# A change to a kernel

A Trainium2 kernel in Tile. Each change is traced through the code before it is run; then its result is given, and at the end why.

## The inputs

From the reference program:

~~~python
D_MODEL = 1024
BATCH = 1
SEQ = 1024
DEPTH = 1
CHUNK = 64
N_PREV_CHUNKS = 8
BAND_CHUNKS = N_PREV_CHUNKS + 1
N_HEADS = 16
HEAD_DIM = 64
D_ATTN = N_HEADS * HEAD_DIM
D_CONV = D_MODEL
CONV_WIDTH = 3
MAX_REL = 256
D_FF = 4 * D_MODEL
N_BRANCHES = 2
EPS = 1e-6
NEG_INF = -1e30
kernel_name = "chunk_causal_hybrid_attn_shortconv_block"
_drawn_inputs = setup_inputs
def setup_inputs(seed: int = 0) -> dict:
    key = jax.random.key(seed)
    ks = jax.random.split(key, 20)
    f32 = jnp.float32
    d_in = 3 * D_ATTN + 3 * D_CONV
    return {
        "x": jax.random.normal(ks[0], (BATCH, SEQ, D_MODEL), f32),
        "norm1_g": 1.0 + 0.05 * jax.random.normal(ks[1], (D_MODEL,), f32),
        "w_in": jax.random.normal(ks[2], (D_MODEL, d_in), f32) * D_MODEL ** -0.5,
        "q_norm_g": 1.0 + 0.05 * jax.random.normal(ks[3], (HEAD_DIM,), f32),
        "k_norm_g": 1.0 + 0.05 * jax.random.normal(ks[4], (HEAD_DIM,), f32),
        "rel_bias": 0.5 * jax.random.normal(ks[5], (N_HEADS, 2 * MAX_REL + 1), f32),
        "conv_w": jax.random.normal(ks[6], (CONV_WIDTH, D_CONV), f32) * CONV_WIDTH ** -0.5,
        "conv_b": 0.02 * jax.random.normal(ks[7], (D_CONV,), f32),
        "w_attn_proj": jax.random.normal(ks[8], (D_ATTN, D_MODEL), f32) * D_ATTN ** -0.5,
        "w_conv_proj": jax.random.normal(ks[9], (D_CONV, D_MODEL), f32) * D_CONV ** -0.5,
        "w_gate": jax.random.normal(ks[10], (D_MODEL, N_BRANCHES * D_MODEL), f32) * D_MODEL ** -0.5,
        "b_gate": 0.02 * jax.random.normal(ks[11], (N_BRANCHES * D_MODEL,), f32),
        "w_out": jax.random.normal(ks[12], (D_MODEL, D_MODEL), f32) * D_MODEL ** -0.5,
        "norm2_g": 1.0 + 0.05 * jax.random.normal(ks[13], (D_MODEL,), f32),
        "w_up": jax.random.normal(ks[14], (D_MODEL, D_FF), f32) * D_MODEL ** -0.5,
        "w_down": jax.random.normal(ks[15], (D_FF, D_MODEL), f32) * D_FF ** -0.5,
    }
def setup_inputs(seed=0):
    import zlib
    import numpy as np
    out = dict(_drawn_inputs(seed))
    spreads = {}
    factors = {'q_norm_g': 8.0, 'k_norm_g': 8.0, 'conv_b': 5.523, 'b_gate': 8.0}
    for name, (base, spread) in spreads.items():
        noise = np.random.default_rng([zlib.crc32(name.encode()), seed]).standard_normal(out[name].shape)
        drawn = base * np.exp(spread * noise) if base else spread * noise
        out[name] = __import__('jax').numpy.asarray(drawn.astype(out[name].dtype))
    for name, factor in factors.items():
        out[name] = (out[name] * factor).astype(out[name].dtype)
    return out
~~~

## The kernel

This version passes the check below.

~~~python
from contextlib import ExitStack
import concourse.bass as bass
import concourse.tile as tile
from concourse import mybir
from concourse._compat import with_exitstack
from concourse.masks import make_identity
F32 = mybir.dt.float32
F32R = mybir.dt.float32r
AF = mybir.ActivationFunctionType
ALU = mybir.AluOpType
AX = mybir.AxisListType
PSUM = bass.MemoryType.PSUM
DRAM = bass.MemoryType.DRAM
P = 128
S = 1024
D = 1024
NH = 16
DH = 64
FF = 4096
NT = S // P
ND = D // P
HC = 512
EPS = 1e-6
NEG = -1e30
C_BG = 0
C_CW = 16
C_CB = 40
C_GQ = 48
C_GK = 49
C_G1 = 50
C_G2 = 58
NSV = 66
@with_exitstack
def block_kernel(ctx, tc, x, xt, wqkv, wcnv, wgate, wcp, wap, wout, wup, wdown,
                 biasw, svec, out):
    nc = tc.nc
    const = ctx.enter_context(tc.tile_pool(name="const", bufs=1))
    apool = ctx.enter_context(tc.tile_pool(name="apool", bufs=2))
    dram = ctx.enter_context(tc.tile_pool(name="dram", bufs=1, space=DRAM))
    psmm = ctx.enter_context(tc.tile_pool(name="psmm", bufs=2, space=PSUM))
    sv = const.tile([P, NSV], F32, name="sv")
    nc.sync.dma_start(sv[:], svec)
    ident = const.tile([P, P], F32, name="ident")
    make_identity(nc, ident)
    ones = const.tile([P, P], F32, name="ones")
    nc.gpsimd.memset(ones[:], 1.0)
    nhalf = const.tile([P, 4], F32, name="nhalf")
    nc.gpsimd.memset(nhalf[:], -0.5)
    gq8 = const.tile([P, 1], F32, name="gq8")
    nc.vector.tensor_scalar(gq8[:], sv[:, C_GQ:C_GQ + 1], DH ** -0.5, None, op0=ALU.mult)
    last = [None]
    def pin(ins):
        if last[0] is not None:
            tc.add_manual_dep(ins.ins, last[0].ins.name, mybir.DependencyInfo(
                mybir.DependencyClass.NoSync, mybir.DependencyReason.DATA), reason="order")
        last[0] = ins
    def matmul(ps, lhsT, rhs, start, stop):
        pin(nc.tensor.matmul(ps, lhsT, rhs, start=start, stop=stop))
    def transpose(o, i):
        pin(nc.tensor.transpose(o, i, ident[:]))
    def split(hi, lo, src, eng=None):
        return (nc.scalar.copy(hi, src),
                (eng or nc.vector).tensor_tensor(lo, src, hi.bitcast(F32), op=ALU.subtract))
    def gate(ins):
        tc.add_manual_dep(ins.ins, last[0].ins.name, mybir.DependencyInfo(
            mybir.DependencyClass.NoSync, mybir.DependencyReason.DATA), reason="order")
        return ins
    def fetch_w(src, shape, name, pool=None):
        raw = (pool or wp[0]).tile([P] + shape, F32, name=f"r_{name}", tag="raw",
                                   bufs=4 if pool else wp[2])
        nc.sync.dma_start(raw[:], src)
        return raw
    def split_w(raw, name, gated=False, eng=None):
        w = wp[0].tile([P, 2] + list(raw.shape[1:]), F32R, name=f"w_{name}", tag="w", bufs=wp[1])
        ins = split(w[:, 0], w[:, 1], raw[:], eng)
        if gated:
            for i in ins:
                gate(i)
        return w
    def load_w(src, shape, name):
        return split_w(fetch_w(src, shape, name), name)
    def load_t(src, name):
        return [load_w(src[u], [4, P], f"{name}_{u}") for u in range(2)]
    def rstd(y, t, v):
        nc.gpsimd.tensor_tensor(y, v, nhalf[:, :v.shape[1]], op=ALU.pow)
        nc.gpsimd.tensor_tensor(t, y, y, op=ALU.mult)
        nc.gpsimd.tensor_tensor(t, t, v, op=ALU.mult)
    turn = [0]
    banks = [(psmm, "mm")] * 2
    def bank(name):
        pool, tag = banks[turn[0] % len(banks)]
        turn[0] += 1
        return pool.tile([P, HC], F32, name=name, tag=tag)
    def t_stages(src, mov, evac, name, order=None):
        st = {}
        def load():
            st["w"] = load_t(src, name)
        def mm(c, kt):
            def go():
                if kt == 0:
                    st[c] = bank(f"ps_{name}_{c}")
                w = st["w"][kt // 4]
                for n, (i, j) in enumerate(((0, 0), (1, 0), (0, 1))):
                    matmul(st[c][:], w[:, i, kt % 4, :], mov[c][:, j, kt, :],
                           kt == 0 and n == 0, kt == ND - 1 and n == 2)
                if kt == ND - 1:
                    evac(c, st[c])
            return go
        return load, [[mm(c, kt) for kt in range(ND)] for c in range(2)]
    def t_layout(*a):
        load, halves = t_stages(*a)
        load()
        for h in halves:
            for f in h:
                f()
    def new_act(name):
        return [apool.tile([P, 2, ND, HC], F32R, name=f"{name}{c}", tag="act") for c in range(2)]
    hT = new_act("hT")
    rr = const.tile([P, 2, NT], F32, name="rr")
    rb = const.tile([P, S], F32, name="rb")
    att = ExitStack()
    a1 = att.enter_context(tc.tile_pool(name="a1", bufs=2))
    wp = (a1, 6, 2)
    attp = ExitStack()
    pst = attp.enter_context(tc.tile_pool(name="pst", bufs=3, space=PSUM))
    pss = attp.enter_context(tc.tile_pool(name="pss", bufs=1, space=PSUM))
    psv = attp.enter_context(tc.tile_pool(name="psv", bufs=1, space=PSUM))
    aoD = [[dram.tile([2, P, HC], F32, name=f"aoD{p}_{c}") for c in range(2)]
           for p in range(NH // 2)]
    gD = [dram.tile([P, S], F32, name=f"gD{t}") for t in range(16)]
    mcD = [dram.tile([P, S], F32, name=f"mcD{t}") for t in range(ND)]
    def row_tile(pool, st):
        xg = pool.tile([P, ND, P], F32, name=f"xt{st}", tag="xt", bufs=3)
        nc.sync.dma_start(xg[:], xt[st])
        nc.vector.tensor_tensor(xg[:], xg[:],
                                sv[:, C_G1:C_G1 + ND].unsqueeze(2).to_broadcast([P, ND, P]),
                                op=ALU.mult)
        so = (st % 4) * P
        h = hT[st // 4]
        split(h[:, 0, :, so:so + P], h[:, 1, :, so:so + P], xg[:])
    def row_scale(pool, sts):
        n, a = len(sts), sts[0]
        w = pool.tile([P, 4, 4], F32, name=f"rw{a}", tag="rw")
        ss, v, y, t = (w[:, i, :n] for i in range(4))
        for st in sts:
            xn = pool.tile([P, D], F32, name=f"xn{st}", tag="xn")
            nc.sync.dma_start(xn[:], x[st * P:(st + 1) * P, :])
            nc.scalar.activation(xn[:], xn[:], AF.Square, accum_out=w[:, 0, st - a:st - a + 1])
        nc.gpsimd.tensor_scalar(v, ss, 1.0 / D, EPS, op0=ALU.mult, op1=ALU.add)
        nc.gpsimd.tensor_scalar(rr[:, 1, a:a + n], v, EPS, None, op0=ALU.mult)
        rstd(y, t, v)
        nc.gpsimd.tensor_scalar(t, t, -0.5, 1.5, op0=ALU.mult, op1=ALU.add)
        nc.gpsimd.tensor_tensor(rr[:, 0, a:a + n], y, t, op=ALU.mult)
    PA = [slice(0, DH), slice(DH, P)]
    class Pair:
        pass
    def qkv_stages(p):
        c = Pair()
        c.ao = [None] * 2
        c.q2, c.k2, c.kk, c.qn = [None] * 2, [None] * 2, [None] * 2, [None] * 2
        c.raw, c.ws = [None] * 4, [None] * 4
        def fetch(u, pool=None):
            c.raw[u] = fetch_w(wqkv[p, u], [2, 384], f"q{p}_{u}", pool)
        def cut(u, gated=True):
            c.ws[u] = split_w(c.raw[u], f"q{p}_{u}", gated)
        def mm(st, dt):
            hf, s4 = st // 4, st % 4
            def go():
                if st == 0 and dt == 0:
                    c.vt = a1.tile([P, NT, 2, 2, DH], F32R, name=f"vt{p}", tag="vt")
                if s4 == 0 and dt == 0:
                    c.qn[hf] = a1.tile([P, 4, 2, P], F32, name=f"qn{p}_{hf}", tag="qn")
                if dt == 0:
                    c.ps = bank(f"psq{p}_{st}")
                def mms(kt, ps, first, end):
                    for i, j in ps:
                        matmul(c.ps[:, :384], hT[hf][:, i, kt, s4 * P:(s4 + 1) * P],
                               c.ws[kt // 2][:, j, kt % 2, :], first and (i, j) == (0, 0),
                               end and (i, j) == (1, 0))
                if p == 0 and st == 0:
                    mms(dt, ((0, 0), (0, 1)), dt == 0, False)
                    if dt == ND - 1:
                        for kt in range(ND):
                            mms(kt, ((1, 0),), False, kt == ND - 1)
                else:
                    mms(dt, ((0, 0), (0, 1), (1, 0)), dt == 0, dt == ND - 1)
                if dt == ND - 1:
                    evac(st, c.ps)
            return go
        def evac(st, ps):
            hf, s4 = st // 4, st % 4
            qk = ps[:, 0:256].rearrange("p (a b) -> p a b", a=4)
            sq = a1.tile([P, 4, DH], F32, name=f"sq{p}_{st}", tag="sq")
            w = a1.tile([P, 4, 4], F32, name=f"qw{p}_{st}", tag="qw")
            ss, v, y, t = (w[:, i, :] for i in range(4))
            nc.scalar.square(sq[:], qk)
            nc.vector.tensor_reduce(ss, sq[:], axis=AX.X, op=ALU.add)
            nc.gpsimd.tensor_scalar(v, ss, 1.0 / DH, rr[:, 1, st:st + 1], op0=ALU.mult, op1=ALU.add)
            rstd(y, t, v)
            nc.gpsimd.tensor_scalar(t, t, -0.5, 1.5, op0=ALU.mult, op1=ALU.add)
            nc.gpsimd.tensor_tensor(y, y, t, op=ALU.mult)
            pv = ps[:, 256:384].rearrange("p (h d) -> p h d", h=2)
            vh, vl = c.vt[:, st, :, 0, :], c.vt[:, st, :, 1, :]
            nc.scalar.activation(vh, pv, AF.Copy, scale=rr[:, 0, st:st + 1])
            nc.vector.scalar_tensor_tensor(vl, pv, rr[:, 0, st:st + 1], vh.bitcast(F32),
                                           op0=ALU.mult, op1=ALU.subtract)
            def normed():
                gate(nc.vector.tensor_tensor(
                    c.qn[hf][:, s4].rearrange("p a (h d) -> p (a h) d", h=2),
                    qk, y.unsqueeze(2).to_broadcast([P, 4, DH]), op=ALU.mult))
            later(QN[0], normed)
        def tr_q(hf):
            def go():
                tq = pst.tile([P, HC], F32, name=f"tq{p}_{hf}", tag="tp")
                for s4 in range(4):
                    transpose(tq[:, s4 * P:(s4 + 1) * P], c.qn[hf][:, s4, 0, :])
                hl = a1.tile([P, 2, HC], F32R, name=f"qh{p}_{hf}", tag="qh", bufs=1)
                nc.scalar.activation(hl[:, 0], tq[:], AF.Copy, scale=gq8[:])
                nc.vector.scalar_tensor_tensor(hl[:, 1], tq[:], gq8[:], hl[:, 0].bitcast(F32),
                                               op0=ALU.mult, op1=ALU.subtract)
                q2 = c.q2[hf] = a1.tile([P, 2, HC], F32R, name=f"q2{p}_{hf}", tag="q2", bufs=3)
                for h in range(2):
                    nc.sync.dma_start(q2[PA[h], h, :].bitcast(F32), hl[PA[h], 0].bitcast(F32))
                    nc.sync.dma_start(q2[PA[1 - h], h, :].bitcast(F32), hl[PA[h], 1].bitcast(F32))
            return go
        def tr_k(hf):
            def go():
                tk = pst.tile([P, HC], F32, name=f"tk{p}_{hf}", tag="tp")
                for s4 in range(4):
                    transpose(tk[:, s4 * P:(s4 + 1) * P], c.qn[hf][:, s4, 1, :])
                kh = a1.tile([P, HC], F32R, name=f"kh{p}_{hf}", tag="kh", bufs=1)
                kk = c.kk[hf] = a1.tile([P, HC], F32R, name=f"kk{p}_{hf}", tag="kk", bufs=3)
                gk = sv[:, C_GK:C_GK + 1]
                nc.scalar.activation(kh[:], tk[:], AF.Copy, scale=gk)
                nc.vector.scalar_tensor_tensor(kk[:], tk[:], gk, kh[:].bitcast(F32),
                                               op0=ALU.mult, op1=ALU.subtract)
                k2 = c.k2[hf] = a1.tile([P, 2, HC], F32R, name=f"k2{p}_{hf}", tag="k2", bufs=3)
                for h in range(2):
                    for o in range(2):
                        nc.sync.dma_start(k2[PA[o], h, :].bitcast(F32), kh[PA[h]].bitcast(F32))
            return go
        tiles = [[mm(st, dt) for dt in range(ND)] for st in range(NT)]
        return c, fetch, cut, tiles, [[tr_q(hf), tr_k(hf)] for hf in range(2)]
    def skip():
        pass
    biast = {}
    def load_bias(p, h):
        if p >= NH // 2:
            return
        bt = biast[p, h] = a2.tile([P, 5 * P], F32, name=f"b{p}_{h}", tag="bias")
        nc.sync.dma_start(bt[:], biasw[2 * p + h])
        nc.gpsimd.memset(bt[0:64, 576:640], NEG)
        nc.gpsimd.memset(bt[64:128, 0:64], NEG)
    def unit_stages(p, c, m, h):
        lo = slice(h * DH, h * DH + DH)
        pr = {}
        def scores(b):
            i = 2 * m + b
            k0, k1 = P * max(0, i - 4), P * (i + 1)
            w = k1 - k0
            qo = (i % 4) * P
            def go():
                sc = pss.tile([P, 2 * HC], F32, name=f"s{p}_{h}_{i}", tag="s")
                q = c.q2[i // 4][:, h, qo:qo + P]
                for f in range(2):
                    a, e = max(k0, f * HC), min(k1, (f + 1) * HC)
                    if a < e:
                        o = f * HC
                        matmul(sc[:, a:e], q, c.k2[f][:, h, a - o:e - o], True, False)
                        matmul(sc[:, a:e], q[lo], c.kk[f][lo, a - o:e - o], False, True)
                pt = a2.tile([P, 5 * P], F32, name=f"p{p}_{h}_{i}", tag="pr", bufs=4)
                sm = a2.tile([P, 3], F32, name=f"sm{p}_{h}_{i}", tag="sm", bufs=4)
                pw = pt[:, :w]
                nc.vector.tensor_tensor_reduce(pw, sc[:, k0:k1], biast[p, h][:, 5 * P - w:], -1.0,
                                               3e38, ALU.add, ALU.min, sm[:, 0:1])
                nc.scalar.activation(pw, pw, AF.Exp, bias=sm[:, 0:1], scale=-1.0,
                                     accum_out=sm[:, 1:2])
                nc.vector.reciprocal(sm[:, 2:3], sm[:, 1:2])
                nc.vector.tensor_scalar(pw, pw, sm[:, 2:3], None, op0=ALU.mult)
                pr[b] = (pt, k0)
                if i == NT - 1:
                    load_bias(p + 1, h)
            return go
        j0 = max(0, 2 * m - 4)
        items = [(j, (0, 1)) for j in range(max(0, 2 * m - 3), 2 * m + 1)]
        if 2 * m - 4 >= 0:
            items.append((2 * m - 4, (0,)))
        items.append((2 * m + 1, (1,)))
        groups, n = [[]], 0
        for it in items:
            if n + len(it[1]) > 4:
                groups.append([])
                n = 0
            groups[-1].append(it)
            n += len(it[1])
        st = {"n": 0}
        def tr(g):
            def go():
                tp = pst.tile([P, HC], F32, name=f"tp{p}_{h}_{m}_{g}", tag="tp")
                n = 0
                for j, bs in groups[g]:
                    for b in bs:
                        src, k0 = pr[b]
                        transpose(tp[:, n * P:(n + 1) * P], src[:, j * P - k0:(j + 1) * P - k0])
                        n += 1
                pt = st[g] = a2.tile([P, 2, HC], F32R, name=f"pt{p}_{h}_{m}_{g}", tag="pt", bufs=3)
                split(pt[:, 0, :n * P], pt[:, 1, :n * P], tp[:, :n * P])
            return go
        def pv(g):
            def go():
                if g == 0:
                    st["av"] = psv.tile([P, 2 * P], F32, name=f"av{p}_{h}_{m}", tag="av")
                av, n = st["av"], 0
                for j, bs in groups[g]:
                    for t in range(2):
                        matmul(av[:, bs[0] * P:(bs[-1] + 1) * P],
                               c.vt[:, j, h].rearrange("p t d -> p (t d)"),
                               st[g][:, t, n * P:(n + len(bs)) * P],
                               st["n"] == 0, st["n"] == 2 * len(items) - 1)
                        st["n"] += 1
                    n += len(bs)
                if g == len(groups) - 1:
                    if m % 2 == 0:
                        c.ao[h] = a2.tile([P, 4 * P], F32, name=f"ao{p}_{h}_{m}", tag="ao", bufs=2)
                    nc.scalar.copy(c.ao[h][:, (m % 2) * 2 * P:(m % 2 + 1) * 2 * P], av[:])
                    if m % 2:
                        for t in range(2):
                            nc.sync.dma_start(aoD[p][m // 2][t, lo, :],
                                                c.ao[h][t * DH:(t + 1) * DH, :])
            return go
        k = len(groups)
        ts = [tr(g) for g in range(k)] + [skip] * (3 - k)
        vs = [pv(g) for g in range(k)] + [skip] * (3 - k)
        return [scores(0), scores(1)], ts, vs
    now = [0]
    due = {}
    def later(n, f):
        due.setdefault(now[0] + n, []).append(f)
    def step():
        now[0] += 1
        for f in due.pop(now[0], []):
            f()
    def weave(main, fill):
        done = 0
        for n, f in enumerate(main):
            f()
            upto = len(fill) * (n + 1) // len(main)
            for g in fill[done:upto]:
                g()
            done = upto
            step()
    def plan_weights(fetch, cut):
        for n, u, f in ((18, 0, fetch), (18, 1, fetch), (28, 0, cut), (36, 1, cut),
                        (38, 2, fetch), (38, 3, fetch), (W2, 2, cut), (W3, 3, cut)):
            later(n, lambda f=f, u=u: f(u))
    W2, W3 = 60, 62
    QN = [7]
    pairs = [qkv_stages(p) for p in range(NH // 2)]
    cur, fetch, cut, tiles, trs = pairs[0]
    with tc.tile_pool(name="ln1", bufs=2) as ln1:
        row_tile(ln1, 0)
        for u in range(4):
            fetch(u, ln1)
        for u in range(4):
            cut(u, False)
        row_tile(ln1, 1)
        row_scale(ln1, [0])
        row_tile(ln1, 2)
        row_scale(ln1, [1, 2])
        plan_weights(*pairs[1][1:3])
        for st in range(NT):
            for n, f in enumerate(tiles[st]):
                f()
                if n == 0:
                    if st + 3 < NT:
                        row_tile(ln1, st + 3)
                    if st in (1, 3, 5):
                        row_scale(ln1, list(range(st + 2, min(st + 4, NT))))
                step()
            if st == 4:
                for f in trs[0]:
                    f()
        QN[0] = 5
    dg = [None]
    def diag(st):
        def go():
            if st == 0:
                dg[0] = a1.tile([P, NT, P], F32, name="dg", tag="qh", bufs=1)
            gate(nc.vector.tensor_scalar(dg[0][:, st, :], ident[:], rr[:, 0, st:st + 1], None,
                                         op0=ALU.mult))
        return go
    def spread_rows(c):
        def go():
            ps = bank(f"rb{c}")
            for s4 in range(4):
                matmul(ps[:, s4 * P:(s4 + 1) * P], ones[:], dg[0][:, 4 * c + s4, :], True, True)
            nc.scalar.copy(rb[:, c * HC:(c + 1) * HC], ps[:])
        return go
    att2 = ExitStack()
    a2 = att2.enter_context(tc.tile_pool(name="a2", bufs=2, side="right"))
    for h in range(2):
        load_bias(0, h)
    def gate_stages(t):
        def ev(c, ps):
            g = a1.tile([P, HC], F32, name=f"gp{t}_{c}", tag="sq")
            nc.vector.tensor_tensor(g[:], ps[:], rb[:, c * HC:(c + 1) * HC], op=ALU.mult)
            nc.sync.dma_start(gD[t][:, c * HC:(c + 1) * HC], g[:])
        load, halves = t_stages(wgate[t], hT, ev, f"g{t}")
        halves[0][0] = (lambda f: lambda: (load(), f()))(halves[0][0])
        return halves[0] + halves[1]
    prev = None
    NG = 4
    for p in range(NH // 2):
        nxt = None
        if p + 1 < NH // 2:
            nxt, fetch, cut, tiles, ntrs = pairs[p + 1]
            if p + 2 < NH // 2:
                plan_weights(*pairs[p + 2][1:3])
            fl = sum(tiles, [])
            fill = (fl[:10] + trs[1][:1] + fl[10:14] + trs[1][1:] + fl[14:42] + ntrs[0][:1]
                    + fl[42:46] + ntrs[0][1:] + fl[46:])
            if p == 0:
                n = fill.index(fl[47])
                fill[n:n] = [diag(st) for st in range(NT)]
                n = fill.index(fl[56])
                fill[n:n] = [spread_rows(0)]
                fill += [spread_rows(1)]
        else:
            gs = sum([gate_stages(t) for t in range(NG)], [])
            fill = gs[:10] + trs[1][:1] + gs[10:14] + trs[1][1:] + gs[14:]
            ntrs = None
        main = []
        for m in range(4):
            for h in range(2):
                u = unit_stages(p, cur, m, h)
                if prev is not None:
                    t, v = prev[1], prev[2]
                    main += [u[0][0], t[0], t[1], u[0][1], t[2], v[0], v[1], v[2]]
                else:
                    main += [u[0][0], skip, skip, u[0][1]] + [skip] * 4
                prev = u
        if nxt is None:
            t, v = prev[1], prev[2]
            main += [t[0], t[1], v[0], t[2], v[1], v[2]]
        weave(main, fill)
        cur, trs = nxt, ntrs
    att2.close()
    attp.close()
    wpool = ctx.enter_context(tc.tile_pool(name="wpool", bufs=2, side="right"))
    psx = ctx.enter_context(tc.tile_pool(name="psx", bufs=6, space=PSUM))
    banks = [(psx, "x")] * 3 + [(psmm, "mm")] + [(psx, "x")] * 3 + [(psmm, "mm")]
    for t in range(NG, 16):
        if t == NG + 2:
            wp = (wpool, 7, 2)
        for f in gate_stages(t):
            f()
    att.close()
    acc = [[None] * 2 for _ in range(ND)]
    with tc.tile_pool(name="bpool", bufs=2) as bpool:
        yc = [bpool.tile([P, 2, ND, HC], F32R, name=f"yc{c}", tag="b") for c in range(2)]
        with tc.tile_pool(name="cv", bufs=1) as cv:
            rb2 = cv.tile([P, S], F32, name="rb2")
            nc.vector.tensor_tensor(rb2[:], rb[:], rb[:], op=ALU.mult)
            for t in range(ND):
                cs = cv.tile([P, S], F32, name=f"cs{t}", tag="cs")
                u = cv.tile([P, S + 2], F32, name=f"u{t}", tag="u")
                y = cv.tile([P, S], F32, name=f"y{t}", tag="y")
                def ev_c(c, ps):
                    cc = slice(c * HC, (c + 1) * HC)
                    nc.vector.tensor_tensor(cs[:, cc], ps[:], rb2[:, cc], op=ALU.mult)
                def ev_x(c, ps):
                    nc.vector.tensor_tensor(u[:, 2 + c * HC:2 + (c + 1) * HC], ps[:],
                                            cs[:, c * HC:(c + 1) * HC], op=ALU.mult)
                def ev_b(c, ps):
                    yy = y[:, c * HC:(c + 1) * HC]
                    nc.vector.tensor_tensor(yy, ps[:], yy, op=ALU.mult)
                    split(yc[c][:, 0, t, :], yc[c][:, 1, t, :], yy)
                t_layout(wcnv[1, t], hT, ev_c, f"c{t}")
                nc.gpsimd.memset(u[:, 0:2], 0.0)
                t_layout(wcnv[2, t], hT, ev_x, f"x{t}")
                cw = [sv[:, C_CW + 8 * j + t:C_CW + 8 * j + t + 1] for j in range(3)]
                nc.vector.tensor_scalar(y[:], u[:, 2:], cw[2], sv[:, C_CB + t:C_CB + t + 1],
                                        op0=ALU.mult, op1=ALU.add)
                for j in (1, 0):
                    nc.vector.scalar_tensor_tensor(y[:], u[:, j:j + S], cw[j], y[:],
                                                   op0=ALU.mult, op1=ALU.add)
                nc.vector.tensor_tensor(y[:], y[:], rb[:], op=ALU.mult)
                t_layout(wcnv[0, t], hT, ev_b, f"b{t}")
        aoT = new_act("aoT")
        with tc.tile_pool(name="mg", bufs=2) as mg:
            for p in range(NH // 2):
                for c in range(2):
                    a = mg.tile([P, 2, HC], F32, name=f"a{p}_{c}", tag="a")
                    nc.sync.dma_start(a[:], aoD[p][c].rearrange("t q s -> q t s"))
                    nc.vector.tensor_tensor(a[:, 0], a[:, 0], a[:, 1], op=ALU.add)
                    split(aoT[c][:, 0, p, :], aoT[c][:, 1, p, :], a[:, 0])
            def gate_of(t, c):
                g = mg.tile([P, HC], F32, name=f"gl{t}_{c}", tag="gl")
                nc.sync.dma_start(g[:], gD[t][:, c * HC:(c + 1) * HC])
                nc.scalar.activation(g[:], g[:], AF.Sigmoid, bias=sv[:, C_BG + t:C_BG + t + 1])
                return g
            for t in range(ND):
                def ev(c, ps, t=t):
                    g = gate_of(ND + t, c)
                    nc.vector.tensor_tensor(g[:], ps[:], g[:], op=ALU.mult)
                    nc.sync.dma_start(mcD[t][:, c * HC:(c + 1) * HC], g[:])
                t_layout(wcp[t], yc, ev, f"cp{t}")
            mT = [bpool.tile([P, 2, ND, HC], F32R, name=f"mT{c}", tag="b") for c in range(2)]
            for t in range(ND):
                def ev(c, ps, t=t):
                    g = gate_of(t, c)
                    mc = mg.tile([P, HC], F32, name=f"mc{t}_{c}", tag="mc")
                    nc.sync.dma_start(mc[:], mcD[t][:, c * HC:(c + 1) * HC])
                    nc.vector.tensor_tensor(g[:], ps[:], g[:], op=ALU.mult)
                    nc.vector.tensor_tensor(g[:], g[:], mc[:], op=ALU.add)
                    split(mT[c][:, 0, t, :], mT[c][:, 1, t, :], g[:])
                t_layout(wap[t], aoT, ev, f"ap{t}")
        h2T = new_act("h2T")
        apl = ctx.enter_context(tc.tile_pool(name="apl", bufs=1, side="right"))
        rb2 = rb
        ssq = [apl.tile([P, HC], F32, name=f"ssq{c}") for c in range(2)]
        for t in range(ND):
            def ev(c, ps, t=t):
                a = acc[t][c] = apl.tile([P, HC], F32, name=f"acc{t}_{c}")
                nc.sync.dma_start(a.rearrange("p (s q) -> p s q", s=4),
                                    xt[4 * c:4 * c + 4, :, t, :].rearrange("s p q -> p s q"))
                nc.vector.tensor_tensor(a[:], ps[:], a[:], op=ALU.add)
                g2 = sv[:, C_G2 + t:C_G2 + t + 1]
                hi = h2T[c][:, 0, t, :]
                nc.scalar.activation(hi, a[:], AF.Copy, scale=g2)
                nc.vector.scalar_tensor_tensor(h2T[c][:, 1, t, :], a[:], g2, hi.bitcast(F32),
                                               op0=ALU.mult, op1=ALU.subtract)
                if t == 0:
                    nc.scalar.square(ssq[c][:], a[:])
                else:
                    sq = apl.tile([P, HC], F32, name=f"sq{t}_{c}", tag="sq2")
                    nc.scalar.square(sq[:], a[:])
                    nc.vector.tensor_tensor(ssq[c][:], ssq[c][:], sq[:], op=ALU.add)
            t_layout(wout[t], mT, ev, f"o{t}")
    def mean_square(c):
        ps = bank(f"ss2_{c}")
        cc = slice(c * HC, (c + 1) * HC)
        matmul(ps[:], ones[:], ssq[c][:], True, True)
        nc.vector.tensor_scalar(rb2[:, cc], ps[:], 1.0 / D, EPS, op0=ALU.mult, op1=ALU.add)
        nc.vector.reciprocal(rb2[:, cc], rb2[:, cc])
    with tc.tile_pool(name="mlp", bufs=2) as mlp:
        NK = FF // 256
        def up(k):
            ut = mlp.tile([P, 2, 2, S], F32R, name=f"ut{k}", tag="ut")
            def ev(f):
                def go(c, ps):
                    q = mlp.tile([P, HC], F32, name=f"rq{k}_{f}_{c}", tag="rq")
                    cc = slice(c * HC, (c + 1) * HC)
                    nc.vector.scalar_tensor_tensor(q[:], ps[:], 0.0, rb2[:, cc],
                                                   op0=ALU.max, op1=ALU.mult)
                    nc.vector.tensor_tensor(q[:], ps[:], q[:], op=ALU.mult)
                    split(ut[:, 0, f, cc], ut[:, 1, f, cc], q[:])
                return go
            s = [t_stages(wup[2 * k + f], h2T, ev(f), f"u{k}_{f}") for f in range(2)]
            for f in range(2):
                s[f][0]()
            for c in range(2):
                for f in range(2):
                    for n, g in enumerate(s[f][1][c]):
                        g()
                        if k == 0 and c == 0 and n == 3:
                            mean_square(f)
            return ut
        def down(k, ut):
            wd = [[load_w(wdown[2 * k + f, n], [4, P], f"d{k}_{f}_{n}") for f in range(2)]
                  for n in range(2)]
            for t in range(ND):
                for c in range(2):
                    ps = bank(f"pd{k}_{t}_{c}")
                    cc = slice(c * HC, (c + 1) * HC)
                    m = 0
                    for f in range(2):
                        for i, j in ((0, 0), (1, 0), (0, 1)):
                            matmul(ps[:], wd[t // 4][f][:, i, t % 4, :], ut[:, j, f, cc],
                                   m == 0, m == 5)
                            m += 1
                    a = acc[t][c]
                    nc.vector.tensor_tensor(a[:], ps[:], a[:], op=ALU.add)
                    if k == NK - 1:
                        nc.sync.dma_start(out[t * P:(t + 1) * P, cc], a[:])
        ut = up(0)
        for k in range(NK):
            nxt = up(k + 1) if k + 1 < NK else None
            down(k, ut)
            ut = nxt
def _layout(inputs):
    import numpy as np
    g = {k: np.asarray(v) for k, v in inputs.items()}
    c = np.ascontiguousarray
    w_in = g["w_in"]
    w = w_in[:, :3072].reshape(4, 2, P, 3, 8, P).transpose(4, 0, 2, 1, 3, 5)
    wqkv = c(w).reshape(8, 4, P, 2, 384)
    def units(a):
        n = a.shape[1] // P
        return c(a.reshape(2, 4, P, n, P).transpose(3, 0, 2, 1, 4))
    wcnv = np.stack([units(w_in[:, 3072 + 1024 * i:4096 + 1024 * i]) for i in range(3)])
    wdown = c(g["w_down"].reshape(32, P, 2, 4, P).transpose(0, 2, 1, 3, 4))
    xt = c(g["x"][0].reshape(8, P, 8, P).transpose(0, 3, 2, 1))
    idx = np.clip(np.arange(P)[:, None] - np.arange(5 * P)[None, :] + 512, -256, 256) + 256
    biasw = c(g["rel_bias"][:, idx])
    sv = np.concatenate([
        g["b_gate"].reshape(16, P).T,
        g["conv_w"].reshape(24, P).T,
        g["conv_b"].reshape(8, P).T,
        np.tile(g["q_norm_g"], 2)[:, None],
        np.tile(g["k_norm_g"], 2)[:, None],
        g["norm1_g"].reshape(8, P).T,
        g["norm2_g"].reshape(8, P).T], axis=1)
    return {
        "x": c(g["x"][0]), "xt": xt, "wqkv": wqkv, "wcnv": c(wcnv), "wgate": units(g["w_gate"]),
        "wcp": units(g["w_conv_proj"]), "wap": units(g["w_attn_proj"]),
        "wout": units(g["w_out"]), "wup": units(g["w_up"]), "wdown": wdown,
        "biasw": biasw, "svec": c(sv),
    }
def kernel(**inputs):
    import concourse.bacc as _bacc
    from concourse.bass_utils import run_bass_kernel_spmd as _run
    nc = _bacc.Bacc("TRN2", target_bir_lowering=False, num_devices=1)
    arrays, args = {}, []
    for name, a in _layout(inputs).items():
        arrays[f"in_{name}_dram"] = a
        args.append(nc.dram_tensor(f"in_{name}_dram", a.shape, mybir.dt.from_np(a.dtype),
                                   kind="ExternalInput").ap())
    args.append(nc.dram_tensor("out_0_dram", (D, S), F32, kind="ExternalOutput").ap())
    with tile.TileContext(nc) as tc:
        block_kernel(tc, *args)
    r = _run(nc, [arrays], core_ids=[0])
    import numpy as np
    return np.ascontiguousarray(r.results[0]["out_0_dram"].T)[None]
~~~

## The check

Each version is built for the chip and then run in the instruction-level simulator with its race detector on. The run must end, and the outputs must be finite and agree with the reference within bounds. A version can fail by a data race, a semaphore race, a deadlock, NaN or inf, wrong values, a read of memory that it has not written, or a refusal by the build. The simulator fills memory that was never written with NaN and refuses most reads of bytes that still belong to an earlier tile. Tile gives a tile its slot at its first write; tiles of one tag take their slots in the order in which the code first writes them, while other ready work may be reordered; a deadlock over slots is found when the kernel is built. The race detector takes semaphore waits and drains, with what follows from them, as order. Queue order serves between TensorE's matmuls and transposes, except in the row-tile case below; on another engine it does not order a compute instruction's write after an earlier compute instruction's read, whatever the distance. It also counts as data races, when nothing orders them, two engines on one PSUM bank and 32-partition quadrant, reads included; two matmuls from different row tiles of one tiling mode into one bank and quadrant; and two Pool instructions in which different Q7 cores both read or both write the same 16 partitions, the cores being counted from each operand's start partition. A wait on an engine's compute instruction covers its earlier compute instructions. Most reads of SBUF or PSUM bytes last written under another tensor's name are refused, padding included.

## Change 1, to the kernel above

~~~diff
--- before.py
+++ after.py
@@ -39,7 +39,7 @@
     dram = ctx.enter_context(tc.tile_pool(name="dram", bufs=1, space=DRAM))
     psmm = ctx.enter_context(tc.tile_pool(name="psmm", bufs=2, space=PSUM))
     sv = const.tile([P, NSV], F32, name="sv")
-    nc.sync.dma_start(sv[:], svec)
+    nc.scalar.dma_start(sv[:], svec)
     ident = const.tile([P, P], F32, name="ident")
     make_identity(nc, ident)
     ones = const.tile([P, P], F32, name="ones")
@@ -67,7 +67,7 @@
         return ins
     def fetch_w(src, shape, name, pool=None):
         raw = (pool or wp[0]).tile([P] + shape, F32, name=f"r_{name}", tag="raw",
-                                   bufs=4 if pool else wp[2])
+                                   bufs=2 if pool else wp[2])
         nc.sync.dma_start(raw[:], src)
         return raw
     def split_w(raw, name, gated=False, eng=None):
@@ -129,15 +129,19 @@
            for p in range(NH // 2)]
     gD = [dram.tile([P, S], F32, name=f"gD{t}") for t in range(16)]
     mcD = [dram.tile([P, S], F32, name=f"mcD{t}") for t in range(ND)]
-    def row_tile(pool, st):
-        xg = pool.tile([P, ND, P], F32, name=f"xt{st}", tag="xt", bufs=3)
-        nc.sync.dma_start(xg[:], xt[st])
-        nc.vector.tensor_tensor(xg[:], xg[:],
-                                sv[:, C_G1:C_G1 + ND].unsqueeze(2).to_broadcast([P, ND, P]),
-                                op=ALU.mult)
+    XB = 4
+    def row_tile(pool, st, parts=1):
+        xg = pool.tile([P, ND, P], F32, name=f"xt{st}", tag="xt", bufs=XB)
         so = (st % 4) * P
         h = hT[st // 4]
-        split(h[:, 0, :, so:so + P], h[:, 1, :, so:so + P], xg[:])
+        n = ND // parts
+        ks = [slice(i * n, (i + 1) * n) for i in range(parts)]
+        for k in ks:
+            nc.sync.dma_start(xg[:, k], xt[st, :, k])
+        for k in ks:
+            g = sv[:, C_G1:C_G1 + ND][:, k].unsqueeze(2).to_broadcast([P, n, P])
+            nc.vector.tensor_tensor(xg[:, k], xg[:, k], g, op=ALU.mult)
+            split(h[:, 0, k, so:so + P], h[:, 1, k, so:so + P], xg[:, k])
     def row_scale(pool, sts):
         n, a = len(sts), sts[0]
         w = pool.tile([P, 4, 4], F32, name=f"rw{a}", tag="rw")
@@ -358,22 +362,24 @@
     pairs = [qkv_stages(p) for p in range(NH // 2)]
     cur, fetch, cut, tiles, trs = pairs[0]
     with tc.tile_pool(name="ln1", bufs=2) as ln1:
-        row_tile(ln1, 0)
+        row_tile(ln1, 0, 2)
         for u in range(4):
-            fetch(u, ln1)
+            fetch(u, ln1 if u < 2 else None)
         for u in range(4):
             cut(u, False)
         row_tile(ln1, 1)
         row_scale(ln1, [0])
         row_tile(ln1, 2)
+        row_tile(ln1, 3)
         row_scale(ln1, [1, 2])
         plan_weights(*pairs[1][1:3])
+        banks = [(psmm, "mm")] * 2 + [(pst, "tp")] * 2
         for st in range(NT):
             for n, f in enumerate(tiles[st]):
                 f()
                 if n == 0:
-                    if st + 3 < NT:
-                        row_tile(ln1, st + 3)
+                    if st + 4 < NT:
+                        row_tile(ln1, st + 4)
                     if st in (1, 3, 5):
                         row_scale(ln1, list(range(st + 2, min(st + 4, NT))))
                 step()
@@ -381,6 +387,7 @@
                 for f in trs[0]:
                     f()
         QN[0] = 5
+        banks = [(psmm, "mm")] * 2
     dg = [None]
     def diag(st):
         def go():
@@ -391,7 +398,7 @@
         return go
     def spread_rows(c):
         def go():
-            ps = bank(f"rb{c}")
+            ps = pst.tile([P, HC], F32, name=f"rb{c}", tag="tp")
             for s4 in range(4):
                 matmul(ps[:, s4 * P:(s4 + 1) * P], ones[:], dg[0][:, 4 * c + s4, :], True, True)
             nc.scalar.copy(rb[:, c * HC:(c + 1) * HC], ps[:])
@@ -420,11 +427,10 @@
             fill = (fl[:10] + trs[1][:1] + fl[10:14] + trs[1][1:] + fl[14:42] + ntrs[0][:1]
                     + fl[42:46] + ntrs[0][1:] + fl[46:])
             if p == 0:
-                n = fill.index(fl[47])
-                fill[n:n] = [diag(st) for st in range(NT)]
-                n = fill.index(fl[56])
-                fill[n:n] = [spread_rows(0)]
-                fill += [spread_rows(1)]
+                for st in range(NT):
+                    fill.insert(fill.index(fl[47 + st]), diag(st))
+                fill.insert(fill.index(fl[58]), spread_rows(0))
+                fill.append(spread_rows(1))
         else:
             gs = sum([gate_stages(t) for t in range(NG)], [])
             fill = gs[:10] + trs[1][:1] + gs[10:14] + trs[1][1:] + gs[14:]
~~~

### Trace

1. Hunks in order.
 - `sv` load moves from `nc.sync` to `nc.scalar`.
 - `fetch_w`: tag `raw` in a passed pool goes from 4 slots to 2.
 - `row_tile`: tag `xt` goes from 3 to 4 slots; the load, the multiply and the split are cut into `parts` slices of the ND axis.
 - ln1 block: row 0 uses `parts=2`; fetches 2 and 3 use `a1`; row 3 is loaded before the loop and the lookahead becomes `st + 4`; `banks` alternates two `mm` and two `tp` entries, and is restored afterwards.
 - `spread_rows`: takes its tile from `pst`, tag `tp`, instead of `bank`.
 - p == 0 fill: the eight `diag` calls are spread before `fl[47]`..`fl[54]`, `spread_rows(0)` moves to before `fl[58]`, and `spread_rows(1)` stays last.

2. `nc.scalar.dma_start(sv[:], svec)`. The Trainium skill states that a DMA from ACT is HWDGE like one from SP; there is no cast, transpose or PSUM operand. Readers (`gq8`, the `C_G1` multiply) read the tile `sv`, so Tile derives a completion wait. The skill also warns that two DMAs sharing one semaphore can satisfy each other's wait; here Tile generates every wait, and the diff adds no hand-written one. Closed.

3. `raw` slots. Units 0 and 1 take the two `ln1` slots. Units 2 and 3 take `wp[0]`=`a1`, `bufs=wp[2]`=2. All four `cut(u, False)` follow and are ungated, so each raw is read right after. The next `a1` raws are pair 1's units 0 and 1 at step 18; they need the release of pair 0's raws 2 and 3, whose readers were traced before step 0. Pair 1's units 2 and 3 at step 38 need cuts at steps 28 and 36. Every release precedes the new first write in code order, so no slot cycle. `w`: 4 of 6 slots for pair 0, two more at steps 28 and 36. The cut at 60 needs pair 0's unit 0, last read at st 7, dt 1 (step 58); the cut at 62 needs unit 1, last read at dt 3 (step 60). Closed.

4. Space. `raw` is 2*384*4 = 3072 bytes per slot, so ln1 loses 6144 bytes. `xt` is 8*128*4 = 4096 bytes, one slot more. ln1 shrinks by 2048 bytes per partition. The `a1` tag `raw` already existed at two slots of the same size. No growth.

5. `row_tile` indices. `xt` is [8,128,8,128]; `xt[st, :, k]` with `k`=slice(0,4) gives [128,4,128], matching `xg[:, k]`. `sv[:, 50:58][:, k]` is an AP sliced again, as `q[lo]` already is, giving [128,4], then broadcast to [128,4,128]. Slices 0:4 and 4:8 cover all 8; with `parts=1`, n = 8 and `ks` is one full slice. Could a half be multiplied before its load? The multiply reads exactly the bytes its DMA writes, under the same tile, so Tile's read-after-write dependency holds it. `split` writes `h[:, 0, k, so:so + P]` and `h[:, 1, ...]`, the same union as before. ACT's copy feeds VectorE's subtract through `hi`. Closed.

6. Row coverage and order. Rows 0 to 3 precede the loop; st = 0..3 load rows 4..7. Tile st reads `hT[st//4]` columns `s4`. Row 4 is traced in st 0 and read in st 4; row 7 in st 3 and read in st 7. The fifth `xt` tile reuses a slot whose readers (multiply and split of row 0) were traced earlier. `row_scale` covers [0], [1,2], [3,4], [5,6], [7] as before: rr for st 3 is written in st 1. Closed.

7. `bank` in ln1. `turn` starts at 0, so st 0,1 use `mm`, 2,3 use `tp`, 4,5 `mm`, 6,7 `tp`. Can the longer-lived `psq` tiles starve `tp`'s three slots? `evac` runs with now = 8*st+7 and `later(7)`, so `normed` (the last reader) is traced at step 8*st+14.
 - psq2 frees at step 30, psq3 at 38.
 - After st 4 (step 40), `tq0_0` takes the third slot and `tk0_0` takes psq2's.
 - psq6 first written after step 48: psq3 is free since 38.
 - psq7 after step 56: `tq0_0` was read at once.
 For `mm`, psq4 at step 32 needs psq0, free at 14. psq5 at 40 needs psq1, free at 22. `normed` is gated on `last[0]`, always an earlier matmul. All first writes are pinned TensorE instructions in code order, and each slot's last reader is traced before the next first write, so no cycle forms.

8. Handover. `QN[0] = 5` is set after psq7's evac, so psq7 is normed at step 70. In weave p = 0, fill holds 64+2+2+8+2 = 78 against main 64. `trs[1][0]` has index 10, reached at n = 9 (78*10//64 = 12; for n = 8 it is 10), after 73 steps. So qn for st 7 exists. Its `tp` slot can come from `tk0_0` or psq6 (free at 62). Restored `banks` gives `mm`; psq4 and psq5 freed at 46 and 54. Closed.

9. Bank contents. A `tp` tile is [P, 512] fp32, one bank. `psq` writes 0:384 and reads 0:256 and 256:384. `start` is true only on the group's first matmul. No second group opens in a live `psq` tile's bank, so the clearing of the whole bank's bits described by the Trainium skill harms nothing. ACT and VectorE reads of one bank fall under Tile's same-bank tracking within a tensor.

10. `spread_rows` on `tp`. Four `True, True` matmuls fill columns 0:512, then `nc.scalar.copy` reads all. Each later `start` clears bits, not data, and nothing accumulates further. The tile has its only reader immediately after, so `tr` tiles in `main` can follow.

11. `dg` has tag `qh`, one slot. Does another `qh` tile come between? `ntrs[0][0]` (a `tr_q`) sits before `fl[42]`; `diag(0)` before `fl[47]` allocates `dg`; the next `tr_q` is in weave p = 1. `spread_rows(1)` ends weave p = 0, so `dg`'s last read precedes it. `spread_rows(0)` reads 0..3, written before `fl[47..50]`; `spread_rows(1)` reads 4..7, written by `fl[54]`. `diag` reads `rr[:, 0, st]`, complete in ln1. `fill.index` finds distinct closures. Closed by `fill.insert(fill.index(fl[58]), spread_rows(0))`.

12. Does spreading the diags disturb `mm` slots? In p = 0, psq(st+2)'s first matmul comes at least 9 fills after psq(st)'s evac, at 1.22 fills a step: about 7 steps, above QN = 5. The extra interleaved calls only lengthen this. `fl[63]` stays at index 76, so its `normed` timing is unchanged. Closed.

13. `turn` is now two lower later. With the eight-entry list, each tile is evacuated directly after its last matmul; only `mean_square` nests, giving two live tiles, and even two on `mm` fit its two slots. Closed.

14. Weighing: no fault found. The riskiest new access is `psq` in `tp`, shared with `tq`/`tk`; it is closed by `later(QN[0], normed)` landing at steps 30 and 38, before the tiles that need those slots. The residual doubt is in the scheduler's handling of the second DMA queue. The forecast is a pass.

Verdict before the run: it passes the check (chance of passing: 90 in 100).

### Result

The version passed the check.

## Why change 1 passed

A near version deadlocked:

~~~text
DeadlockException: Deadlock detected!
Tile r_q3_0_1608 (needed by I-1609, InstDMACopy from kernel.py::71) is waiting for a slot of tag 'raw' of pool 'a1' (bufs=2); all of that tag's slots are held by r_q2_2_1053, r_q2_3_1055.
Tile b1_1_1326 (needed by I-1327, InstDMACopy from kernel.py::255) is waiting for a slot of tag 'bias' of pool 'a2' (bufs=2); all of that tag's slots are held by b0_1_627, b1_0_1224.
Tile rb0_1309 (needed by I-1310, InstMatmult from kernel.py::58) is waiting for a slot of tag 'mm' of pool 'psmm' (bufs=2); all of that tag's slots are held by psq1_6_1158, psq1_7_1286.
[cut]
~~~

From that version to this one:

~~~diff
--- before.py
+++ after.py
@@ -374,4 +374,5 @@
         row_scale(ln1, [1, 2])
         plan_weights(*pairs[1][1:3])
+        banks = [(psmm, "mm")] * 2 + [(pst, "tp")] * 2
         for st in range(NT):
             for n, f in enumerate(tiles[st]):
@@ -387,4 +388,5 @@
                     f()
         QN[0] = 5
+        banks = [(psmm, "mm")] * 2
     dg = [None]
     def diag(st):
@@ -397,5 +399,5 @@
     def spread_rows(c):
         def go():
-            ps = bank(f"rb{c}")
+            ps = pst.tile([P, HC], F32, name=f"rb{c}", tag="tp")
             for s4 in range(4):
                 matmul(ps[:, s4 * P:(s4 + 1) * P], ones[:], dg[0][:, 4 * c + s4, :], True, True)
~~~

The easiest place to break was `fill.insert(fill.index(fl[58]), spread_rows(0))`. It traces `rb0` inside tile 7 of pair 1, after `fl[56]` has opened `psq1_7` and before `fl[63]` ends it.

At that point `psq1_6` is also live. Its `evac` runs in `fl[55]` (fill index 67, main trip n = 55), and `later(QN[0], normed)` with QN 5 runs its last reader after trip n = 59. `spread_rows(0)`, index 70, is traced in trip n = 58.

The near version took `rb0` by `bank`, so from `mm`. Its message names `psq1_6` and `psq1_7` as the holders of both slots. `normed` is gated on a matmul that `pin` puts after `rb0`'s matmul, and `rb0` waits for `normed`: a cycle. The `raw` and `bias` waits in the message are likely consequences.

Here `ps = pst.tile([P, HC], F32, name=f"rb{c}", tag="tp")` takes a slot whose other users at that point are read by copies or splits that carry no gate; the `psq` tiles that pair 0 put in `tp`, whose `normed` is gated, were all read by step 70. The earlier kernel kept `rb0` in `mm` safely because it stood before `fl[56]`, ahead of `psq1_7`.

The rule comes from the code (`pin`, `gate`) and the message (two slots held).

The trace in hindsight. Step 10 decides it: `rb0` sits in `tp` and "has its only reader immediately after". It never counts `mm` at `fl[58]`, where `psq1_6` and `psq1_7` fill both slots, so it does not show why the move was needed.

Step 14 is false in "The riskiest new access is `psq` in `tp`": those slots free at steps 30, 38, 62 and 70, ahead of their next users, while the near version fails at `rb0`.

The recounted figures hold: 78 fills against 64, index 10 reached at n = 9 after 73 steps, 9 fills or about 7 steps in step 12, and 6144 less 4096 bytes in step 4. The pass settles step 14's doubt about the second DMA queue in the simulator only; a chip is not run.

To carry over. When a PSUM tile's allocation is moved into the middle of another accumulation in pinned matmul order, count the live tiles of its tag at that point, including any whose last reader is deferred and gated on a later matmul.
